# A change to a kernel

A Trainium2 kernel in raw Bass. Each change is traced through the code before it is run; then its result is given, and at the end why.

## The inputs

From the reference program:

~~~python
D_MODEL = 1024
BATCH = 1
SEQ = 512
DEPTH = 2
CTX_LEN = 256
GRID_W = 64
D_MIX = D_MODEL
ML_HEADS = 4
ML_DV = D_MIX // (2 * ML_HEADS)
ML_DK = ML_DV // 2
ML_CHUNK = 64
CONV_W = 5
NA_HEADS = 8
NA_DH = (D_MIX - ML_HEADS * ML_DV) // NA_HEADS
NA_WIN_H = 8
NA_WIN_W = 16
NA_QB = 16
NA_BAND_W = 2 * NA_WIN_W
ROPE_BASE = 10000.0
PEER_HEADS = 8
PEER_NKEYS = 128
PEER_EXPERTS = PEER_NKEYS * PEER_NKEYS
PEER_TOPK = 16
PEER_DKEY = 256
PEER_TB = 128
N_MOD = 6
ML_QK_W = 2 * ML_HEADS * ML_DK
ML_V_W = ML_HEADS * ML_DV
ML_G_W = 4 * ML_HEADS
NA_W = NA_HEADS * NA_DH
D_IN = ML_QK_W + 2 * ML_V_W + ML_G_W + 3 * NA_W
DEEPNORM_ALPHA = (2.0 * DEPTH) ** 0.25
DEEPNORM_BETA = (8.0 * DEPTH) ** -0.25
LN_EPS = 1e-5
kernel_name = 'hybrid_mlstm_natten_peer_dit'
_drawn_inputs = setup_inputs
def setup_inputs(seed: int = 0) -> dict:
    key = jax.random.key(seed)
    ks = jax.random.split(key, 20)
    f32 = jnp.float32
    def nrm(k, shape, scale):
        return scale * jax.random.normal(k, shape, f32)
    L = DEPTH
    gate_base = jnp.repeat(jnp.array([0.0, 3.0, 0.0, 3.0], f32), ML_HEADS)
    return {
        'x': nrm(ks[0], (BATCH, SEQ, D_MODEL), 1.0),
        'c': nrm(ks[1], (BATCH, D_MODEL), 1.0),
        'ctx': nrm(ks[2], (BATCH, CTX_LEN, D_MODEL), 1.0),
        'c_ctx': nrm(ks[3], (D_MODEL,), 1.0),
        'ada_w': nrm(ks[4], (L, D_MODEL, N_MOD * D_MODEL), D_MODEL ** -0.5),
        'ada_b': nrm(ks[5], (L, N_MOD * D_MODEL), 0.02),
        'w_in': nrm(ks[6], (L, D_MODEL, D_IN), D_MODEL ** -0.5),
        'b_gate': gate_base + nrm(ks[7], (L, ML_G_W), 0.1),
        'conv_w': nrm(ks[8], (L, CONV_W, ML_QK_W), CONV_W ** -0.5),
        'ml_norm_w': 1.0 + nrm(ks[9], (L, ML_V_W), 0.1),
        'na_rpb': nrm(ks[10], (L, NA_HEADS, 2 * NA_WIN_H - 1, 2 * NA_WIN_W - 1), 0.1),
        'w_out': nrm(ks[11], (L, D_MIX, D_MODEL), DEEPNORM_BETA * D_MIX ** -0.5),
        'ln1_w': 1.0 + nrm(ks[12], (L, D_MODEL), 0.1),
        'ln1_b': nrm(ks[13], (L, D_MODEL), 0.02),
        'peer_wq': nrm(ks[14], (L, D_MODEL, PEER_HEADS * PEER_DKEY), D_MODEL ** -0.5),
        'peer_keys': nrm(ks[15], (L, PEER_HEADS, 2, PEER_NKEYS, PEER_DKEY // 2), (PEER_DKEY // 2) ** -0.5),
        'peer_up': nrm(ks[16], (L, PEER_EXPERTS, D_MODEL), D_MODEL ** -0.5),
        'peer_down': nrm(ks[17], (L, PEER_EXPERTS, D_MODEL), DEEPNORM_BETA),
        'ln2_w': 1.0 + nrm(ks[18], (L, D_MODEL), 0.1),
        'ln2_b': nrm(ks[19], (L, D_MODEL), 0.02),
    }
def setup_inputs(seed=0):
    import zlib
    import numpy as np
    out = dict(_drawn_inputs(seed))
    spreads = {}
    factors = {'na_rpb': 4.967}
    for name, (base, spread) in spreads.items():
        noise = np.random.default_rng([zlib.crc32(name.encode()), seed]).standard_normal(out[name].shape)
        drawn = base * np.exp(spread * noise) if base else spread * noise
        out[name] = jnp.asarray(drawn.astype(out[name].dtype))
    for name, factor in factors.items():
        out[name] = (out[name] * factor).astype(out[name].dtype)
    return out
~~~

## The kernel

This version passes the check below. Parts that the changes do not touch are left out, as marked.

~~~python
from contextlib import ExitStack
import numpy as np
import concourse.bass as bass
from concourse import mybir
F32 = mybir.dt.float32
U32 = mybir.dt.uint32
BF16 = mybir.dt.bfloat16
ALU = mybir.AluOpType
ACT = mybir.ActivationFunctionType
AX = mybir.AxisListType
P = 128
D = 1024
KD = D // P
L = 2
CTX, SEQ = 256, 512
NT, NCT = (CTX + SEQ) // P, CTX // P
T = CTX + SEQ
GRID_W = 64
ROWS = SEQ // GRID_W
MLH, DV, DK = 4, 128, 64
NAH, DH = 8, 64
QB, BAND, WIN = 16, 32, 16
NBAND = GRID_W // QB
BAND_LO = [min(max(b * QB - WIN // 2, 0), GRID_W - BAND) for b in range(NBAND)]
LOC = ROWS * BAND
N_MOD = 6
SH1, SC1, G1, SH2, SC2, G2 = range(N_MOD)
D_IN = 3088
COL_ML, COL_V, COL_O, COL_G, COL_NQ, COL_NK, COL_NV = 0, 512, 1024, 1536, 1552, 2064, 2576
PH, NKEY, TOPK = 8, 128, 16
# ... lines 31 to 35 left out
RING = 8
EXP_AT, NORM_AT = 11, 14
LEAD = 2
# ... lines 39 to 52 left out
C_ID, C_ROT, C_TRI, C_IOTA, C_KEEP, C_MASK, C_COS, C_SIN, C_END = 0, 128, 256, 512, 528, 528, 1552, 2064, 2576
# ... lines 54 to 78 left out
    def __init__(self, eng, sem, token=None):
        self.eng, self.sem, self.token, self.n = eng, sem, token, 0
# ... lines 81 to 90 left out
    q_ctx = l < L - 1
# ... lines 92 to 118 left out
N_BLK = 21 * P
# ... lines 120 to 128 left out
    return [(0, 1), (1, 2), (2, 3), (3, NT - 1), (NT - 1, NT)] if l < L - 1 else [(0, 1), (1, NT - NCT - 1), (NT - NCT - 1, NT - NCT)]
SETTLE_FIRST = (2, 4, 6, 8, 10)
SETTLE_REST = (1, 3, 5, 7)
# ... lines 132 to 137 stand in the diff
OUT_BANK = (3, 6)
TURN_LAG, VALUES_LAG, KEEP_LAG = 2, 3, 4
# ... lines 140 to 142 left out
def key_chunks(m, tiles):
    return range(m * 2 * PH // tiles, (m + 1) * 2 * PH // tiles)
# ... lines 145 to 156 left out
def build(nc, xin, cT, consts, ada_w, ada_b, w_in, wg, bg, convw, ml_norm_w, bias, w_out, ln1, wqT, keysT,
          updown, ln2, mod_d, negm_d, out):
    with ExitStack() as ctx:
        def sb(name, shape, dt=F32):
            return ctx.enter_context(nc.sbuf_tensor(name, shape, dt))
        X = sb("X", [P, NT, D])
        CN = sb("CN", [P, C_KEEP])
# ... lines 164 to 174 left out
        class Region:
            def __init__(self, at=0):
                self.at = at
            def __call__(self, *shape):
                n = int(np.prod(shape))
                v = arena[:, self.at:self.at + n]
                self.at += n
                assert self.at <= ARENA_W, self.at
                if len(shape) == 2:
                    return v.rearrange("p (a b) -> p a b", a=shape[0])
                if len(shape) == 3:
                    return v.rearrange("p (a b c) -> p a b c", a=shape[0], b=shape[1])
                return v
# ... lines 188 to 204 left out
        mixer_top = r.at
        r = Region(mixer_top)
        uT = r(KD, T)
# ... lines 208 to 210 left out
        wgs = r(KD, 16)
        convs = r(4, 5)
        bgs = r(2)
# ... lines 214 to 225 left out
        li, lf, lnl, cum = [r(T)[0:8, :] for _ in range(4)]
# ... lines 227 to 232 left out
        mixT = r(KD, T)
        mixT_end = r.at
        assert 2 * N_BLK <= mixT_end - mixer_top
        H = r(NT, 512)
# ... lines 237 to 246 left out
        def diagonal(h, i):
            at, step = (wd_at, mixer_top)[h % 2] + at_f(i, i), N_BLK + at_b(i, i) - at_f(i, i)
# ... lines 249 to 255 left out
        masks = r(NBAND, LOC)
        vlat_at = r.at - NBAND * LOC - (NT - NCT) * 512
# ... lines 258 to 276 stand in the diff
        tv = r(2, TOPK)
        ti = r(2, TOPK).bitcast(U32)
        cand = r(256)
        oh = cand
        tt = r(TOPK)
        pos = r(TOPK).bitcast(U32)
        hilo = r(2, TOPK).bitcast(U32)
# ... lines 284 to 312 stand in the diff
            if name not in sems:
                sems[name] = ctx.enter_context(nc.semaphore(name))
            return sems[name]
        barrier = sem("stage_barrier")
        bar_n = {}
        def meet(e, who):
            bar_n[who] = bar_n.get(who, 0) + 1
            e.drain()
            e.sem_inc(barrier, 1)
            e.wait_ge(barrier, 5 * bar_n[who])
            e.sem_inc(sem("stage_passed"), 1)
# ... lines 324 to 335 left out
        BANKS = [7, 8]
        @block.sync
        def _(e):
            e.dma_start(sT[:], cT).then_inc(sem("c_loaded"), 16)
            for g in range(4):
                e.dma_start(adab0[32 * g:32 * g + 32, :], bias_of[0, 0, g:g + 1, :].to_broadcast([32, 512])).then_inc(sem("adab0_loaded"), 16)
            for n in range(KD // 2):
                e.dma_start(adaw[:, n], ada_w[0].rearrange("(k p) n -> p k n", p=P)[:, 2 * n:2 * n + 2, 0:ADA_GROUP]).then_inc(sem(f"adaw_loaded{n}"), 16)
            e.dma_start(CN[:], consts[:, 0:C_KEEP]).then_inc(sem("const_loaded"), 16)
            e.dma_start(X[:], xin.rearrange("(t p) d -> p t d", p=P)).then_inc(sem("x_loaded"), 16)
            e.wait_ge(sem("x_loaded"), 16)
            e.wait_ge(sem("const_loaded"), 16)
            meet(e, "sp")
# ... lines 349 to 355 stand in the diff
                wv = w_in[l].rearrange("(k p) n -> p k n", p=P)
                chunks = [COL_ML + c * P for c in range(4)] + [COL_NQ + c * P for c in range(4)] + [COL_NK + c * P for c in range(4)]
# ... lines 358 to 377 left out
                for b in range(NBAND):
                    for q in range(P // BAND):
                        at = (q % 2) * GRID_W + BAND_LO[b]
# ... lines 381 to 384 left out
                for h in range(MLH):
                    if h >= 2:
                        e.wait_ge(sem("L.decay_ready"), (h - 1) * NT)
                    for d in range(2):
                        e.dma_start(negm[:, h % 2, d, :], negm_d[l, d, h:h + 1, :].to_broadcast([P, T])).then_inc(sem(f"L.negm_loaded{h % 2}"), 16)
                e.dma_start(masks.rearrange("p a b -> p (a b)"), consts[:, C_MASK:C_MASK + NBAND * LOC]).then_inc(sem("L.masks_loaded"), 16)
                for n in range(2 * NBAND):
                    if n == 2:
                        e.wait_ge(sem("L.num_ready"), MLH * (NT - (0 if l < L - 1 else NCT)))
                        e.dma_start(wo[:], w_out[l].rearrange("(k p) n -> p k n", p=P)).then_inc(sem("L.wo_loaded"), 16)
                    if n >= 2:
                        e.wait_ge(sem("L.bias_used"), 4 * (n - 1))
                    e.dma_start(biasb[:, n % 2], bias[l, n // 2][:, 4 * (n % 2):4 * (n % 2) + 4, :]).then_inc(sem(f"L.bias_loaded{n % 2}"), 16)
                meet(e, "sp")
                cnd = 0 if l < L - 1 else 1
                if l == 0:
# ... lines 401 to 421 stand in the diff
                    mod_row(sc2r, 1, SC2, "L.u_rows_changed")
                    mod_row(sh2r, 1, SH2, "L.u_rows_changed")
# ... lines 424 to 433 left out
        def _(e):
            def ada_columns(l, rows):
                for cb in range(4):
                    mm = e.transpose(ps[7][:, cb * P:(cb + 1) * P], rows[:, cb * P:(cb + 1) * P], ident)
# ... lines 438 to 442 left out
                    e.wait_ge(sem("mod_row"), group)
# ... lines 444 to 455 left out
            e.wait_ge(sem("mod_row"), 1)
# ... lines 457 to 460 left out
            for l in range(L):
# ... lines 462 to 468 left out
                for n, (kind, i, part, ev) in enumerate(jobs):
# ... lines 470 to 474 left out
                    bank = ps[n % BANKS[l]]
                    cols = slice(CTX, T) if part == "x" else slice(0, CTX)
                    width = SEQ if part == "x" else CTX
                    if kind == "T":
                        tiles = range(NCT, NT) if part == "x" else range(NCT)
                        for a, t in enumerate(tiles):
                            mm = e.transpose(bank[:, a * P:(a + 1) * P], X[:, t, i * P:(i + 1) * P], ident)
                    elif kind == "G":
# ... lines 483 to 491 stand in the diff
                        for k in range(KD):
                            mm = e.matmul(bank[:, 0:width], wch[:, c % 3, k, :], uT[:, k, cols], start=(k == 0), stop=(k == KD - 1))
                    elif kind == "R":
                        e.wait_ge(sem("L.silu_done"), i + 1)
                        mm = e.matmul(bank[:], rot, ysil[:, i % 2, :], start=True, stop=True)
                    elif kind == "X":
                        e.wait_ge(sem("L.gates_done"), 1)
                        for a, g in enumerate((gF, gB, eF, eB)):
                            for t in range(NT):
                                o = (a * NT + t) * 8
                                mm = e.transpose(bank[:, o:o + 8], g[:, t * P:(t + 1) * P], ident[0:8, 0:8])
                    elif kind in "VO":
# ... lines 504 to 506 left out
                        for k in range(KD):
                            mm = e.matmul(bank[:], uT[:, k, i * P:(i + 1) * P], wtok[:, s, k, :], start=(k == 0), stop=(k == KD - 1))
# ... lines 509 to 518 left out
                            e.wait_ge(sem("mod_row"), ADA_PER_LAYER + 1)
# ... lines 520 to 570 left out
                def values(n):
# ... lines 572 to 576 left out
                    for a in range(first, 4):
                        vt = 2 * b + a if a < 2 else 2 * NBAND + a - 2
                        mm = e.matmul(ps[OUT_BANK[n % 2]][:, 0:P], vband[:, vt, (h // 2) * P:(h // 2 + 1) * P],
                                      probT[:, n % 2, a * P:(a + 1) * P], start=(a == first), stop=(a == 3))
                    mm.then_inc(sem("L.o_mm"), 1)
                def turn_mlstm(k):
# ... lines 583 to 585 left out
                    for h in range(MLH):
                        mm = e.transpose(ps[7][:, h * P:(h + 1) * P], H[:, t0 + k, h * P:(h + 1) * P], ident)
                    mm.then_inc(sem("L.mlT"), 1)
                for n in range(len(att) + VALUES_LAG):
# ... lines 590 to 594 left out
                        values(n - VALUES_LAG)
                    k = mlstm_tile_at(n, 4, NT - t0)
# ... lines 597 to 626 stand in the diff
                        mm = e.transpose(ps[4 + k // 4][:, (k % 4) * P:(k % 4 + 1) * P], u_next[:, k * P:(k + 1) * P], ident)
                    mm.then_inc(sem("L.uT_mm"), 1)
                def key_scores(unit, h, bank, reads):
# ... lines 630 to 642 stand in the diff
                    un = t * PH + h
                    for k in range(TOPK):
# ... lines 645 to 654 stand in the diff
                        turn_u(t + 1)
                    with e.Fori(3, PH - LEAD - 1) as h:
                        unit(t, h, h + LEAD + 1)
                    if more:
                        e.wait_ge(sem("L.uT_ready"), t + 2)
# ... lines 660 to 681 stand in the diff
        @block.scalar
        def _(e):
# ... lines 684 to 688 left out
            for l in range(L):
                q_ctx = l < L - 1
# ... lines 691 to 701 left out
                for n, (kind, i, part, ev) in enumerate(jobs):
                    if ev != "a":
                        continue
                    bank = ps[n % BANKS[l]]
                    width = SEQ if part == "x" else CTX
# ... lines 707 to 712 left out
                    if kind == "T":
                        cnd = 1 if part == "x" else 0
                        ins = e.activation(uT[:, i, tc], bank[:, 0:width], ACT.Identity, scale=mod_scalar(l, SC1, i, cnd),
# ... lines 716 to 723 stand in the diff
                    elif kind == "Q":
                        if part == "x":
                            ins = e.activation(nq[:, i, CTX:T].rearrange("p (b r c) -> p r b c", b=NBAND, r=ROWS),
# ... lines 727 to 779 left out
                for n in range(len(att) + TURN_LAG):
# ... lines 781 to 789 left out
                    if n >= TURN_LAG:
# ... lines 791 to 795 left out
                        e.activation(probT[:, m % 2, a0:512], ps[4 + m % 2][:, a0:512], ACT.Copy).then_inc(sem("L.pT_ready"), 1)
                    k = mlstm_tile_at(n, 5, NT - t0)
                    if k is not None:
                        t = t0 + k
# ... lines 800 to 815 stand in the diff
                    e.wait_ge(sem("L.key_mm"), t * PH)
                    e.sem_inc(sem("act_token"), 1)
                    for j in range(2):
                        ins = e.activation(uTs[:, 4 * j:4 * j + 4, :], ps[4 + j][:, :].rearrange("p (k n) -> p k n", k=4), ACT.Copy)
                    ins.then_inc(sem("L.uT_ready"), 1)
                def gate_exp(un, slot):
                    e.wait_ge(sem("L.route_done"), un + 1)
                    e.sem_inc(sem("act_token"), 1)
                    e.activation(gate_all[:, bass.ds(slot * TOPK, TOPK)], gate_all[:, bass.ds(slot * TOPK, TOPK)], ACT.Exp).then_inc(sem("L.gexp"), 1)
                def root(t):
# ... lines 826 to 844 stand in the diff
                    with e.Fori(PH - LEAD, PH) as h:
                        unit(t, h, more)
                    if not first:
                        e.wait_ge(sem("L.tile_done"), t)
                        e.sem_inc(sem("act_token"), 1)
                    e.wait_ge(sem("L.acc_ready"), t + 1)
                    e.sem_inc(sem("act_token"), 1)
                    for hf in range(2):
                        ins = e.activation(ysb[:, hf * 512:(hf + 1) * 512], ps[hf][:], ACT.Copy)
# ... lines 854 to 865 stand in the diff
                            tile(t, True, False)
                    else:
                        tile(ta, tb < nt, ta == 0)
# ... lines 869 to 872 left out
        def _(e):
            e.memset(epsc[:], EPS).then_inc(sem("eps_set"), 1)
            meet(e, "pool")
            for l in range(L):
                q_ctx = l < L - 1
                if l == 0:
                    for group in range(1, ADA_GROUPS):
                        al, i = group // ADA_PER_LAYER, group % ADA_PER_LAYER
                        if group >= 2:
                            e.wait_ge(sem("mod_row"), group)
                        for g in range(4):
                            e.dma_start(adab1[32 * g:32 * g + 32, :], bias_of[al, i, g:g + 1, :].to_broadcast([32, 512])).then_inc(sem("adab1_loaded"), 16)
# ... lines 885 to 889 left out
                        if i:
                            e.wait_ge(sem("mod_row"), group + 1)
# ... lines 892 to 896 left out
                for n in range(2 * NBAND):
                    e.wait_ge(sem(f"L.bias_loaded{n % 2}"), 16 * (n // 2 + 1))
                    for q in range(4):
# ... lines 900 to 908 stand in the diff
                            e.wait_ge(sem("L.idx_ready"), un * 2 + (k // RING + 1))
# ... lines 910 to 916 stand in the diff
                    reset(e, "pool", "L.")
        @block.vector
        def _(e):
# ... lines 920 to 933 left out
                ins.then_inc(sem("mod_row"), 1)
# ... lines 935 to 942 left out
            for l in range(L):
# ... lines 944 to 1106 left out
                for n in range(len(att) + KEEP_LAG):
# ... lines 1108 to 1120 left out
                    if 1 <= n <= len(att):
# ... lines 1122 to 1126 left out
                        e.tensor_scalar(prob[:, s, a0:512], prob[:, s, a0:512], rinv[:, s:s + 1], None, ALU.mult).then_inc(sem("L.p_ready"), 1)
# ... lines 1128 to 1130 left out
                    if n >= KEEP_LAG:
# ... lines 1132 to 1136 left out
                        if b < NBAND:
                            dst = mixT[o:o + DH, 4 + h // 2, CTX:T].rearrange("p (r w) -> p r w", w=GRID_W)[:, :, b * QB:(b + 1) * QB]
                            src = src.rearrange("p (r c) -> p r c", r=ROWS)
                        else:
# ... lines 1141 to 1150 stand in the diff
                        ins = e.tensor_tensor(w[:, c], ps[2 * (m % 2) + hf][:], g1r[:, cond_of[t], c], ALU.mult)
                    ins.then_inc(sem("L.y_read"), 1)
                    e.wait_ge(sem("L.y_read"), m + 1)
# ... lines 1154 to 1156 left out
                    e.bn_aggr(mv, lns.rearrange("p a b -> p (a b)")).then_inc(sem("L.var1"), 1)
                    e.wait_ge(sem("L.var1"), m + 1)
                    e.wait_ge(sem("L.sd1"), m + 1)
                    ch.link(e.reciprocal(sd[:, 1:2], sd[:, 0:1]))
# ... lines 1161 to 1167 stand in the diff
                    UN = TOPK
                    def route(un, slot, bank=2):
                        e.wait_ge(sem("L.key_mm"), un + 1)
                        e.sem_inc(sem("L.dve_token"), 1)
# ... lines 1172 to 1220 left out
                        e.tensor_scalar(gate_all[:, bass.ds(slot * UN, UN)], tt, tt[:, 0:1], None, ALU.subtract).then_inc(sem("L.route_done"), 1)
                        e.wait_ge(sem("L.route_done"), un + 1)
                        yield
                    def stage_index(slot, half):
                        e.tensor_copy(idx16[:, 8 * half:8 * half + 8], eidx_all[:, bass.ds(slot * UN + 8 * half, 8)]).then_inc(sem("L.idx_ready"), 1)
                    def gate_norm(un, slot):
                        e.wait_ge(sem("L.gexp"), un + 1)
                        e.sem_inc(sem("dve_token"), 1)
                        g = gate_all[:, bass.ds(slot * TOPK, TOPK)]
                        lc.link(e.tensor_reduce(gsum[:, 0:1], g, AX.X, ALU.add))
                        lc.link(e.reciprocal(gsum[:, 1:2], gsum[:, 0:1]))
                        lc.link(e.tensor_scalar(g, g, gsum[:, 1:2], None, ALU.mult))
                    def make_diag(un, k, slot):
                        e.wait_ge(sem("L.act_done"), un * UN + (k + 1))
                        e.wait_ge(sem("L.slot_done"), un * UN + (k - 1 + RING))
                        e.tensor_scalar(diag[:, k % 2, :], ident, acts[:, k:k + 1], gate_all[:, bass.ds(slot * UN + k, 1)], ALU.mult, ALU.mult).then_inc(sem("L.diag_ready"), 1)
                    def unit(t, h, next_slot, own_slot, route_next, more_steps, more_at):
                        un = t * PH + h
                        lc.restart()
# ... lines 1240 to 1246 stand in the diff
                                stage_index(next_slot, k // RING)
                            for _ in range(3):
                                next(steps, None)
                            if k in more_at:
                                next(more_steps, None)
                            if k == EXP_AT:
                                assert next(steps, None) is None
                            if k == NORM_AT and route_next:
                                gate_norm(un + LEAD, h)
                        make_diag(un, TOPK - 1, own_slot)
                    def modulate(t, changed):
# ... lines 1258 to 1260 left out
                        e.sem_inc(sem("dve_token"), 1)
# ... lines 1262 to 1293 left out
                    def tile(t, more, first, late):
                        lc.restart()
                        lc.link(e.tensor_copy(u, u_next))
                        settling = iter(()) if first else settle(t - 1, late)
                        moving = modulate(t + 1, l < L - 1 and not first) if more else iter(())
                        unit(t, 0, PH - 1, PH - LEAD, True, settling, SETTLE_FIRST)
                        unit(t, 1, 0, PH - LEAD + 1, True, settling, SETTLE_REST)
                        unit(t, 2, 1, 0, True, moving, MODULATE_AT)
                        assert next(settling, None) is None and next(moving, None) is None
                        with e.Fori(3, PH - LEAD) as h:
                            unit(t, h, h - 1, h - LEAD, True, iter(()), ())
                        with e.Fori(PH - LEAD, PH) as h:
                            unit(t, h, h - 1, h - LEAD, more, iter(()), ())
                        if not more:
                            lc.restart()
                            for _ in settle(t, l < L - 1):
                                pass
# ... lines 1311 to 1332 stand in the diff
                        else:
                            tile(ta, tb < nt, ta == 0, ta > NCT)
# ... lines 1335 to 1383 left out
~~~

## The check

Each version is built for the chip and then run in the instruction-level simulator with its race detector on. The run must end, and the outputs must be finite and agree with the reference within bounds. A version can fail by a data race, a semaphore race, a deadlock, NaN or inf, wrong values, a read of memory that it has not written, or a refusal by the build. The simulator fills memory that was never written with NaN and refuses most reads of bytes that still belong to an earlier tile. The race detector takes semaphore waits and drains, with what follows from them, as order. Queue order serves between TensorE's matmuls and transposes, except in the row-tile case below; on another engine it does not order a compute instruction's write after an earlier compute instruction's read, whatever the distance. It also counts as data races, when nothing orders them, two engines on one PSUM bank and 32-partition quadrant, reads included; two matmuls from different row tiles of one tiling mode into one bank and quadrant; and two Pool instructions in which different Q7 cores both read or both write the same 16 partitions, the cores being counted from each operand's start partition. A wait on an engine's compute instruction covers its earlier compute instructions. Most reads of SBUF or PSUM bytes last written under another tensor's name are refused, padding included.

## Change 1, to the kernel above

~~~diff
--- before.py
+++ after.py
@@ -132,6 +132,10 @@
 MODULATE_AT = (2, 4)
 SQRT_AT = 13
 KEY_AT = 8
+FOLDS = 4 * PH
+FOLD_AT = (1, 3, 5, 7)
+FOLD_EVAC_AT = (3, 5, 7, 9)
+LATE_KEY_AT = 11
 def attention_jobs(l):
     return [(b, h) for b in range(NBAND + (NCT if l < L - 1 else 0)) for h in range(NAH)]
 SCORE_SLOTS = 3
@@ -258,19 +262,17 @@
         assert proj_top + ADA_GROUP <= vlat_at and vlat_at + (NT - NCT) * 512 <= ARENA_W - 512 - ADA_GROUP
         vlat = Region(vlat_at)(NT - NCT, 512)
         r = Region()
-        wk = r(KD, 2 * PH * NKEY)
-        wk_flat = wk.rearrange("p k n -> p (k n)")
+        wk = r(2 * PH, KD, NKEY)
+        wk_heads = wk.rearrange("p (h f) k n -> p h f k n", f=2)
         sc2r, sh2r = r(D), r(D)
-        keys_at = r.at
-        u = r(D)
+        uTs = r(KD, P)
         u_next = r(D)
-        uTs = r(KD, P)
-        g2r = r(D)
+        zero = r(P)
+        assert r.at <= mixer_top
+        r = Region(mixT_end)
         ln2r = r(2, D)
-        junk = r(D)
-        prod = junk.bitcast(BF16).rearrange("p (a d) -> p a d", a=2)
+        keys = ln2r.rearrange("p a (b n) -> p (a b) n", n=NKEY)
         diag = r(2, P)
-        zero = r(P)
         idx16 = r(TOPK).bitcast(U32)
         sc = r(2, NKEY)
         cand2 = sc.rearrange("p a b -> p (a b)")
@@ -284,29 +286,34 @@
         e1 = r(2, TOPK)
         eidx_all = r(PH * TOPK).bitcast(U32)
         gate_all = r(PH * TOPK)
-        ysb = r(D)
         gsum = r(PH)
         dots = r(TOPK)
         acts = r(TOPK)
         lns2 = r(2, 6)
         mv2 = r(2)
         sd2 = r(2)
-        ring = r(RING, 2 * D)
-        keys = Region(keys_at)(2 * PH, NKEY)
-        assert keys_at + 2 * PH * NKEY <= mixer_top
-        r = Region(mixT_end)
-        ln1r = r(2, D)
-        wq_slots = [r(D)]
         assert r.at <= heads_top
         r = Region(heads_top)
+        wo_at = r.at
         wo = r(KD, D)
         assert r.at <= wd_at + 2 * N_BLK
+        residual_at = r.at
         g1r = r(2, D)
+        ln1r = r(2, D)
         tmp = r(2, D)
-        wq_slots += [r(D), r(D)]
         lns = r(2, 6)
         mv = r(2)
         sd = r(2)
+        u = r(D)
+        r = Region(residual_at)
+        last_slot = r(2 * D)
+        g2r = r(D)
+        junk = r(D)
+        ysb = r(D)
+        prod = junk.bitcast(BF16).rearrange("p (a d) -> p a d", a=2)
+        WO_SLOTS, MIX_SLOTS = KD * D // (2 * D), KD * T // (2 * D)
+        ring = [Region(wo_at + n * 2 * D)(2 * D) for n in range(WO_SLOTS)] + [Region(mixer_top + n * 2 * D)(2 * D) for n in range(MIX_SLOTS)] + [last_slot]
+        assert len(ring) == RING
         ps = [ctx.enter_context(nc.psum_tensor(f"ps{i}", [P, 512], F32)) for i in range(8)]
         sems = {}
         def sem(name):
@@ -349,7 +356,8 @@
             for l in range(L):
                 jobs = proj_jobs(l)
                 e.dma_start(wgs[:], wg[l]).then_inc(sem("L.small_loaded"), 16)
-                e.dma_start(bgs[0:8, :], bg[l]).then_inc(sem("L.small_loaded"), 16)
+                for s in range(4):
+                    e.dma_start(bgs[32 * s:32 * s + 8, :], bg[l]).then_inc(sem("L.small_loaded"), 16)
                 e.dma_start(convs[:], convw[l]).then_inc(sem("L.small_loaded"), 16)
                 e.dma_start(cosr, consts[:, C_COS:C_COS + SEQ]).then_inc(sem("L.rotary_loaded"), 16)
                 e.dma_start(sinr, consts[:, C_SIN:C_SIN + SEQ]).then_inc(sem("L.rotary_loaded"), 16)
@@ -401,21 +409,22 @@
                     e.wait_ge(sem("mod_stored"), 64 * len(STORED_GROUPS))
                 def mod_row(dst, cnd, v, name):
                     e.dma_start(dst, mod_d[l, cnd:cnd + 1, v * D:(v + 1) * D].to_broadcast([P, D])).then_inc(sem(name), 16)
+                def load_head(h):
+                    e.dma_start(wk[:, 2 * h:2 * h + 2].rearrange("p c k n -> p c (k n)"),
+                                wqT[l, 2 * h * P:(2 * h + 2) * P, :].rearrange("(c p) d -> p c d", p=P)).then_inc(sem(f"L.wq_loaded{h}"), 16)
                 mod_row(g1r[:, cnd], cnd, G1, "L.row1_loaded")
+                e.dma_start(ln1r[:].rearrange("p a b -> p (a b)"), ln1[l:l + 1, :].to_broadcast([P, 2 * D])).then_inc(sem("L.row1_loaded"), 16)
+                mod_row(sc2r, cnd, SC2, "L.u_rows_loaded")
+                mod_row(sh2r, cnd, SH2, "L.u_rows_loaded")
                 e.dma_start(keys[:], keysT[l]).then_inc(sem("L.keys_loaded"), 16)
-                for c in range(2 * PH):
-                    if c >= len(wq_slots):
-                        e.wait_ge(sem("L.wk_mm"), 2 * (c - len(wq_slots) + 1))
-                    e.dma_start(wq_slots[c % len(wq_slots)], wqT[l, c * P:(c + 1) * P, :]).then_inc(sem(f"L.wq_loaded{c % len(wq_slots)}"), 16)
-                    if c == 0:
-                        e.dma_start(ln1r[:].rearrange("p a b -> p (a b)"), ln1[l:l + 1, :].to_broadcast([P, 2 * D])).then_inc(sem("L.row1_loaded"), 16)
-                    if c == 2:
-                        if l < L - 1:
-                            mod_row(g1r[:, 1], 1, G1, "L.row1_loaded")
-                        mod_row(sc2r, cnd, SC2, "L.u_rows_loaded")
-                        mod_row(sh2r, cnd, SH2, "L.u_rows_loaded")
-                meet(e, "sp")
+                load_head(0)
+                if l < L - 1:
+                    mod_row(g1r[:, 1], 1, G1, "L.g1_lat_loaded")
+                for h in range(1, PH):
+                    load_head(h)
+                e.wait_ge(sem("L.ln1_done"), 1)
                 mod_row(g2r, cnd, G2, "L.row2_loaded")
+                e.wait_ge(sem("L.wk_mm"), FOLDS)
                 e.dma_start(ln2r[:].rearrange("p a b -> p (a b)"), ln2[l:l + 1, :].to_broadcast([P, 2 * D])).then_inc(sem("L.row2_loaded"), 16)
                 if l < L - 1:
                     e.wait_ge(sem("L.u_ready"), NCT)
@@ -483,9 +492,12 @@
                         if i == 0 and part == "x":
                             e.wait_ge(sem("L.proj_evac_v"), n_t["v"])
                             e.wait_ge(sem("L.proj_evac_a"), n_t["a"])
-                            e.wait_ge(sem("L.small_loaded"), 48)
+                            e.wait_ge(sem("L.small_loaded"), 96)
+                        piece = width // 4
                         for k in range(KD):
-                            mm = e.matmul(bank[0:8, 0:width], wgs[:, k, 8 * i:8 * i + 8], uT[:, k, cols], start=(k == 0), stop=(k == KD - 1))
+                            for s in range(4):
+                                mm = e.matmul(bank[32 * s:32 * s + 8, 0:piece], wgs[:, k, 8 * i:8 * i + 8],
+                                              uT[:, k, cols.start + s * piece:cols.start + (s + 1) * piece], start=(k == 0), stop=(k == KD - 1))
                     elif kind in "MQK":
                         c = i + {"M": 0, "Q": 4, "K": 8}[kind]
                         e.wait_ge(sem(f"L.wch_loaded{c % 3}"), 16 * (c // 3 + 1))
@@ -597,30 +609,31 @@
                     if k is not None:
                         turn_mlstm(k)
                 meet(e, "pe")
-                e.wait_ge(sem("L.wo_loaded"), 16)
-                for t in range(t0, NT):
-                    m = t - t0
-                    if m >= 2:
+                nt = NT - t0
+                def out_half(m, hf):
+                    if m == 0 and hf == 0:
+                        e.wait_ge(sem("L.wo_loaded"), 16)
+                    if m >= 2 and hf == 0:
                         e.wait_ge(sem("L.y_read"), m - 1)
-                    for hf in range(2):
-                        for k in range(KD):
-                            mm = e.matmul(ps[2 * (m % 2) + hf][:], mixT[:, k, t * P:(t + 1) * P], wo[:, k, hf * 512:(hf + 1) * 512],
-                                          start=(k == 0), stop=(k == KD - 1))
-                    mm.then_inc(sem("L.y_ready"), 1)
-                    for c in key_chunks(m, NT - t0):
-                        if c == 0:
-                            e.wait_ge(sem("L.keys_loaded"), 16)
-                        e.wait_ge(sem(f"L.wq_loaded{c % len(wq_slots)}"), 16 * (c // len(wq_slots) + 1))
-                        for j in range(2):
-                            n = 2 * c + j
-                            if n >= 4:
-                                e.wait_ge(sem("L.wk_evac"), n - 3)
-                            for k in range(4):
-                                mm = e.matmul(ps[4 + n % 4][:, k * P:(k + 1) * P], wq_slots[c % len(wq_slots)][:, (4 * j + k) * P:(4 * j + k + 1) * P],
-                                              keys[:, c, :], start=True, stop=True)
-                            mm.then_inc(sem("L.wk_mm"), 1)
-                meet(e, "pe")
-                nt = NT - t0
+                    for k in range(KD):
+                        mm = e.matmul(ps[2 * (m % 2) + hf][:], mixT[:, k, (t0 + m) * P:(t0 + m + 1) * P], wo[:, k, hf * 512:(hf + 1) * 512],
+                                      start=(k == 0), stop=(k == KD - 1))
+                    if hf == 1:
+                        mm.then_inc(sem("L.y_ready"), 1)
+                    if hf == 1 and m == nt - 1:
+                        e.wait_ge(sem("L.y_ready"), nt)
+                        e.sem_inc(sem("L.slot_done"), RING - 1)
+                def fold(h, q):
+                    n, c, j = 4 * h + q, 2 * h + q // 2, q % 2
+                    if n == 0:
+                        e.wait_ge(sem("L.keys_loaded"), 16)
+                    if q == 0:
+                        e.wait_ge(sem(f"L.wq_loaded{h}"), 16)
+                    if n >= 2:
+                        e.wait_ge(sem("L.wk_evac"), n - 1)
+                    for k in range(4):
+                        mm = e.matmul(ps[6 + n % 2][:, k * P:(k + 1) * P], wk[:, c, 4 * j + k, :], keys[:, c, :], start=True, stop=True)
+                    mm.then_inc(sem("L.wk_mm"), 1)
                 def turn_u(t):
                     e.wait_ge(sem("L.u_ready"), t + 1)
                     for k in range(KD):
@@ -630,13 +643,30 @@
                     if reads is not None:
                         e.wait_ge(sem("L.route_read"), reads)
                     for k in range(KD):
-                        mm = e.matmul(bank[:, 0:2 * NKEY], uTs[:, k, :], wk_flat[:, bass.ds(h * (2 * NKEY) + k * (2 * PH * NKEY), 2 * NKEY)],
+                        mm = e.matmul(bank[:, 0:2 * NKEY], uTs[:, k, :], wk_heads[:, bass.ds(h, 1), :, k, :].rearrange("p a f n -> p (a f) n"),
                                       start=(k == 0), stop=(k == KD - 1))
                     mm.then_inc(sem("L.key_mm"), 1)
+                def first_scores(h):
+                    e.wait_ge(sem("L.uT_ready"), 1)
+                    e.wait_ge(sem("L.wk_evac"), 4 * (h + 1))
+                    if h == LEAD:
+                        e.wait_ge(sem("L.y_read"), nt)
+                    key_scores(h, h, ps[4 + h] if h < LEAD else ps[2], None)
+                for x in range(2 * nt):
+                    out_half(x // 2, x % 2)
+                    if x == 3:
+                        turn_u(0)
+                    if 4 <= x < 4 + LEAD + 1:
+                        for q in range(4):
+                            fold(x - 4, q)
+                    if 5 <= x < 5 + LEAD:
+                        first_scores(x - 5)
+                first_scores(LEAD)
+                e.sem_inc(sem("pe_token"), 1)
                 def weigh(n, k):
                     e.wait_ge(sem("L.diag_ready"), n + (k + 1))
                     for hf in range(2):
-                        mm = e.matmul(ps[hf][:], diag[:, k % 2, :], ring[:, k % RING, D + hf * 512:D + (hf + 1) * 512],
+                        mm = e.matmul(ps[hf][:], diag[:, k % 2, :], ring[k % RING][:, D + hf * 512:D + (hf + 1) * 512],
                                       start=False, stop=False, skip_group_check=True)
                     mm.then_inc(sem("L.slot_done"), 1)
                 def unit(t, h, key_head):
@@ -645,10 +675,30 @@
                         if k == KEY_AT and key_head is not None:
                             key_scores(un + LEAD + 1, key_head, ps[2], un + LEAD + 2)
                         weigh(un * TOPK, k)
-                def tile(t, more):
+                def folding_unit(h):
+                    for k in range(TOPK):
+                        if k in FOLD_AT:
+                            fold(h + LEAD + 1, FOLD_AT.index(k))
+                        if k == LATE_KEY_AT:
+                            e.wait_ge(sem("L.wk_evac"), 4 * (h + LEAD + 2))
+                            key_scores(h + LEAD + 1, h + LEAD + 1, ps[2], h + LEAD + 2)
+                        weigh(h * TOPK, k)
+                def tile(t, more, first=False):
                     e.wait_ge(sem("L.acc_free"), t + 1)
                     for hf in range(2):
-                        e.matmul(ps[hf][:], zero, ln2r[:, 0, 0:512], start=True, stop=False, skip_group_check=True)
+                        e.matmul(ps[hf][:], zero, CN[:, 0:512], start=True, stop=False, skip_group_check=True)
+                    if first:
+                        for h in range(3):
+                            folding_unit(h)
+                        turn_u(t + 1)
+                        for h in range(3, PH - LEAD - 1):
+                            folding_unit(h)
+                        e.wait_ge(sem("L.uT_ready"), t + 2)
+                        e.sem_inc(sem("pe_token"), 1)
+                        with e.Fori(PH - LEAD - 1, PH) as h:
+                            unit(t, h, h + (LEAD + 1 - PH))
+                        close(t)
+                        return
                     with e.Fori(0, 3) as h:
                         unit(t, h, h + LEAD + 1)
                     if more:
@@ -660,22 +710,18 @@
                         e.sem_inc(sem("pe_token"), 1)
                     with e.Fori(PH - LEAD - 1, PH) as h:
                         unit(t, h, h + (LEAD + 1 - PH) if more else None)
+                    close(t)
+                def close(t):
                     for hf in range(2):
-                        mm = e.matmul(ps[hf][:], zero, ln2r[:, 0, 0:512], start=False, stop=True, skip_group_check=True)
+                        mm = e.matmul(ps[hf][:], zero, CN[:, 0:512], start=False, stop=True, skip_group_check=True)
                     mm.then_inc(sem("L.acc_ready"), 1)
-                turn_u(0)
-                e.wait_ge(sem("L.uT_ready"), 1)
-                for h in range(LEAD):
-                    key_scores(h, h, ps[2 + h], None)
-                key_scores(LEAD, LEAD, ps[2], LEAD + 1)
-                e.wait_ge(sem("L.row2_loaded"), 32)
                 e.wait_ge(sem("L.zero_set"), 1)
                 for ta, tb in tile_spans(l):
                     if tb - ta > 1:
                         with e.Fori(ta, tb) as t:
                             tile(t, True)
                     else:
-                        tile(ta, tb < nt)
+                        tile(ta, tb < nt, ta == 0)
                 if l < L - 1:
                     meet(e, "pe")
                     reset(e, "pe", "L.")
@@ -716,8 +762,10 @@
                                            bias=mod_scalar(l, SH1, i, cnd))
                     elif kind == "G":
                         if i == 0 and part == "x":
-                            e.wait_ge(sem("L.small_loaded"), 48)
-                        ins = e.activation((li, lf)[i][:, tc], bank[0:8, 0:width], ACT.Identity, bias=bgs[0:8, i:i + 1])
+                            e.wait_ge(sem("L.small_loaded"), 96)
+                        piece = width // 4
+                        for s in range(4):
+                            ins = e.activation((li, lf)[i][:, tc.start + s * piece:tc.start + (s + 1) * piece], bank[32 * s:32 * s + 8, 0:piece], ACT.Identity, bias=bgs[32 * s:32 * s + 8, i:i + 1])
                     elif kind == "M":
                         at = 262 if part == "x" else 2
                         ins = e.activation(raw[:, i % 2, at:at + width], bank[:, 0:width], ACT.Copy)
@@ -800,16 +848,14 @@
                         e.wait_ge(sem("L.mlT"), k + 1)
                         e.activation(mixT[:, 0:MLH, t * P:(t + 1) * P], ps[7][:, :].rearrange("p (h t) -> p h t", h=MLH), ACT.Copy).then_inc(sem("L.mlT_evac"), 1)
                 meet(e, "act")
-                for t in range(t0, NT):
-                    e.wait_ge(sem("L.var1"), t - t0 + 1)
+                nt = NT - t0
+                def root_first(m):
+                    e.wait_ge(sem("L.var1"), m + 1)
                     e.activation(sd[:, 0:1], mv[:, 1:2], ACT.Sqrt, bias=epsc[:, 0:1]).then_inc(sem("L.sd1"), 1)
-                    for c in key_chunks(t - t0, NT - t0):
-                        for j in range(2):
-                            n = 2 * c + j
-                            e.wait_ge(sem("L.wk_mm"), n + 1)
-                            e.activation(wk[:, 4 * j:4 * j + 4, c * NKEY:(c + 1) * NKEY], ps[4 + n % 4][:, :].rearrange("p (k n) -> p k n", k=4), ACT.Copy).then_inc(sem("L.wk_evac"), 1)
-                meet(e, "act")
-                nt = NT - t0
+                def fold_out(h, q):
+                    n, c, j = 4 * h + q, 2 * h + q // 2, q % 2
+                    e.wait_ge(sem("L.wk_mm"), n + 1)
+                    e.activation(wk[:, c, 4 * j:4 * j + 4, :], ps[6 + n % 2][:, :].rearrange("p (k n) -> p k n", k=4), ACT.Copy).then_inc(sem("L.wk_evac"), 1)
                 def keep_uT(t):
                     e.wait_ge(sem("L.uT_mm"), t + 1)
                     e.sem_inc(sem("act_token"), 1)
@@ -826,19 +872,25 @@
                     e.wait_ge(sem("L.var2"), t + 1)
                     e.sem_inc(sem("act_token"), 1)
                     e.activation(sd2[:, 0:1], mv2[:, 1:2], ACT.Sqrt, bias=epsc[:, 0:1]).then_inc(sem("L.sd2"), 1)
-                def unit(t, h, route, settled=None):
+                def unit(t, h, route, settled=None, folded=None):
                     un = t * PH + h
                     for k in range(TOPK):
                         e.wait_ge(sem("L.dot_done"), un * TOPK + (k + 1))
                         e.activation(acts[:, k:k + 1], dots[:, k:k + 1], ACT.Gelu_apprx_tanh).then_inc(sem("L.act_done"), 1)
+                        if folded is not None and k in FOLD_EVAC_AT:
+                            fold_out(folded, FOLD_EVAC_AT.index(k))
                         if k == EXP_AT and route:
                             gate_exp(un + LEAD, h)
                         if k == SQRT_AT and settled is not None:
                             root(settled)
                 def tile(t, more, first):
-                    unit(t, 0, True, None if first else t - 1)
-                    with e.Fori(1, PH - LEAD - 1) as h:
-                        unit(t, h, True)
+                    if first:
+                        for h in range(PH - LEAD - 1):
+                            unit(t, h, True, None, h + LEAD + 1)
+                    else:
+                        unit(t, 0, True, t - 1)
+                        with e.Fori(1, PH - LEAD - 1) as h:
+                            unit(t, h, True)
                     if more:
                         keep_uT(t + 1)
                     unit(t, PH - LEAD - 1, True)
@@ -854,12 +906,21 @@
                     ins.then_inc(sem("L.acc_free"), 1)
                     if not more:
                         root(t)
+                root_first(0)
+                root_first(1)
                 e.wait_ge(sem("L.uT_mm"), 1)
                 for j in range(2):
                     ins = e.activation(uTs[:, 4 * j:4 * j + 4, :], ps[4 + j][:, :].rearrange("p (k n) -> p k n", k=4), ACT.Copy)
                 ins.then_inc(sem("L.uT_ready"), 1)
+                for h in range(LEAD + 1):
+                    for q in range(4):
+                        fold_out(h, q)
+                    if h == 0:
+                        root_first(2)
                 for h in range(LEAD):
                     gate_exp(h, PH - LEAD + h)
+                for m in range(3, nt):
+                    root_first(m)
                 for ta, tb in tile_spans(l):
                     if tb - ta > 1:
                         with e.Fori(ta, tb) as t:
@@ -900,9 +961,7 @@
                         ins = e.tensor_tensor(biasb[:, n % 2, q, :], biasb[:, n % 2, q, :], masks[:, n // 2, :], ALU.add)
                     ins.then_inc(sem("L.bias_ready"), 1)
                 meet(e, "pool")
-                meet(e, "pool")
                 nt = NT - (0 if q_ctx else NCT)
-                e.sem_inc(sem("L.slot_done"), RING)
                 with e.Fori(0, nt * PH) as un:
                     for k in range(TOPK):
                         if k % RING == 0:
@@ -910,7 +969,7 @@
                             e.sem_inc(sem("pool_token"), 1)
                         e.wait_ge(sem("L.slot_done"), un * TOPK + (k + 1))
                         e.sem_inc(sem("pool_token"), 1)
-                        e.indirect_dma_start(ring[:, k % RING, :], None, updown,
+                        e.indirect_dma_start(ring[k % RING], None, updown,
                                              bass.IndirectOffsetOnAxis(ap=idx16[:, k:k + 1], axis=0)).then_inc(sem(f"rows{k % RING}"), 16)
                 if l < L - 1:
                     meet(e, "pool")
@@ -1141,10 +1200,13 @@
                             dst = mixT[o:o + DH, 4 + h // 2, (b - NBAND) * P:(b - NBAND + 1) * P]
                         e.tensor_copy(dst, src).then_inc(sem("L.o_att"), 1)
                 meet(e, "dve")
-                e.wait_ge(sem("L.row1_loaded"), 48 if q_ctx else 32)
-                for t in range(t0, NT):
-                    m = t - t0
+                def residual_norm(m):
+                    t = t0 + m
                     w = tmp[:, m % 2, :]
+                    if m == 0:
+                        e.wait_ge(sem("L.row1_loaded"), 32)
+                    if q_ctx and t == NCT:
+                        e.wait_ge(sem("L.g1_lat_loaded"), 16)
                     e.wait_ge(sem("L.y_ready"), m + 1)
                     for hf in range(2):
                         c = slice(hf * 512, (hf + 1) * 512)
@@ -1161,7 +1223,6 @@
                     ch.link(e.tensor_scalar(w, w, mv[:, 0:1], sd[:, 1:2], ALU.subtract, ALU.mult))
                     ch.link(e.tensor_tensor(w, w, ln1r[:, 0, :], ALU.mult))
                     ch.link(e.tensor_tensor(X[:, t, :], w, ln1r[:, 1, :], ALU.add))
-                meet(e, "dve")
                 if True:
                     nt = NT - t0
                     u_before = 0 if l == 0 else PH * NT
@@ -1240,7 +1301,7 @@
                         steps = route(un + LEAD, h) if route_next else iter(())
                         for k in range(TOPK):
                             e.wait_ge(sem(f"rows{k % RING}"), un * 32 + (32 * u_before + 16 * (k // RING + 1)))
-                            e.tensor_tensor_reduce(prod[:, k % 2, :], ring[:, k % RING, 0:D], u, 1.0, 0.0, ALU.mult, ALU.add, dots[:, k:k + 1]).then_inc(sem("L.dot_done"), 1)
+                            e.tensor_tensor_reduce(prod[:, k % 2, :], ring[k % RING][:, 0:D], u, 1.0, 0.0, ALU.mult, ALU.add, dots[:, k:k + 1]).then_inc(sem("L.dot_done"), 1)
                             if k >= 1:
                                 make_diag(un, k - 1, own_slot)
                             if k % RING == RING - 1:
@@ -1311,22 +1372,31 @@
                     e.memset(zero, 0.0).then_inc(sem("L.zero_set"), 1)
                     e.sem_inc(sem("L.route_read"), 1)
                     e.sem_inc(sem("L.acc_free"), 1)
+                    residual_norm(0)
                     e.wait_ge(sem("L.u_rows_loaded"), 32)
                     lc.restart()
                     lc.link(e.tensor_tensor(u_next, X[:, t0, :], sc2r, ALU.mult))
                     e.tensor_tensor(u_next, u_next, sh2r, ALU.add).then_inc(sem("L.u_ready"), 1)
                     e.wait_ge(sem("L.u_ready"), 1)
+                    residual_norm(1)
+                    residual_norm(2)
                     for h in range(LEAD):
                         lc.restart()
-                        for _ in route(h, PH - LEAD + h, 2 + h % 2):
+                        for _ in route(h, PH - LEAD + h, 4 + h):
                             pass
                         if h == 0:
                             stage_index(PH - LEAD, 0)
                             stage_index(PH - LEAD, 1)
+                    residual_norm(3)
                     for h in range(LEAD):
                         gate_norm(h, PH - LEAD + h)
-                    e.wait_ge(sem("L.row2_loaded"), 32)
+                    for m in range(4, nt):
+                        residual_norm(m)
+                    e.sem_inc(sem("L.ln1_done"), 1)
+                    e.sem_inc(sem("L.slot_done"), 1)
                     for ta, tb in tile_spans(l):
+                        if ta == 1:
+                            e.wait_ge(sem("L.row2_loaded"), 32)
                         if tb - ta > 1:
                             with e.Fori(ta, tb) as t:
                                 tile(t, True, False, ta > NCT)
~~~

### Trace

1. Hunks in order.
- Constants: `FOLDS`=32, `FOLD_AT`, `FOLD_EVAC_AT`, `LATE_KEY_AT`.
- Layout: `wk` becomes [16,8,128]. `keys` aliases `ln2r`. `ring` becomes a list of eight slots over `wo`, `mixT` and `g1r`. `g2r`, `junk` and `ysb` lie over `ln1r` and `tmp`.
- SP: `bgs` is loaded four times; heads go straight into `wk`; new `L.g1_lat_loaded`, `L.ln1_done`, and a wait on `L.wk_mm`; one meet is gone.
- PE: gate matmuls in four column groups; `out_half`, `fold` and `first_scores` interleaved; banks 0-3, 6/7, 4/5 and 2; `slot_done` += 7; `folding_unit`.
- ACT: gate evacuation in four pieces, `root_first`, `fold_out`, folds inside units of the first tile.
- Pool: one meet and the `slot_done` += 8 removed.
- DVE: `residual_norm` interleaved, routes from banks 4 and 5, `ln1_done`, `slot_done` += 1, later `row2_loaded` wait.

2. Gates. `bank[32 * s:32 * s + 8, 0:piece]` gives piece 128 (x) or 64 (ctx). Does each `start` clear another group's bits? The groups lie in different quadrants, and the Trainium skill's PSUM page clears only the bank × written quadrants, so they are independent. Loads on `L.small_loaded`: 16+64+16 = 96, and both printed waits say 96. Any DVE wait on it lies in left-out lines.

3. Layout sums. `wk` 16384, `sc2r`/`sh2r` to 18432, `uTs` 19456, `u_next` 20480, `zero` 20608 words, with an assert against `mixer_top`, whose value is left out. Ring: `wo` 8192/2048 = 4 slots, `mixT` 6144/2048 = 3, `last_slot` 1; total 8 = `RING`. `last_slot` covers `g1r` exactly, `g2r` and `junk` cover `ln1r`, `ysb` covers `tmp[0]`, and `u` lies beyond `sd`.

4. Is `ln1r` still being read when `g2r` is loaded? `ln1_done` is a bare `sem_inc`, which does not itself wait for completion. The preceding operation is `ch.link(e.tensor_tensor(X[:, t, :], w, ln1r[:, 1, :], ALU.add))`. The instruction is emitted before `link` runs, so any wait of `link` follows it, but its body is left out. Dependent chains such as `reciprocal` after `tensor_reduce` rely on that wait. On that reading `g2r`, `junk` and `ysb` are safe.

5. `keys` over `ln2r`: the `ln2` load waits `L.wk_mm` ≥ 32. Folds: 12 before the tiles and 20 in units 0..4, total 32. The zero matmuls now read `CN[:, 0:512]`, which is loaded, 528 wide and multiplied by `zero`. Closed.

6. Folding in place: `fold` reads `wk[:, c, 4j+k]`, and `fold_out` writes the same half after `wk_mm` ≥ n+1. Bank 6+n%2 is reused after `wk_evac` ≥ n-1, the evacuation of n-2. `key_scores` reads f with stride 1024 and n contiguous, 256 columns, the same values as before. The operand has more dimensions than the output but the same element count.

7. PSUM before the tiles. `turn_u(0)` writes 4/5 at x=3. `first_scores(0)` writes 4 at x=5 after `uT_ready` ≥ 1, so ACT has read both banks. `first_scores(1)` uses 5. `first_scores(2)` uses 2 after `y_read` ≥ nt. This wait also protects banks 0/1 from the tile's opening matmul, despite `acc_free` being raised early. The next score on bank 2 waits `route_read` ≥ 4: the initial 1 plus routes 0, 1, 2. Closed.

8. Is there a cycle in the prologue? PE x=0..3 needs nothing late. `turn_u(0)` needs DVE norm 0, which needs y_ready 1 and ACT `root_first(0)`. ACT then wants var1=2, supplied by norm 1 after y_ready 2. PE x=4 needs y_read 1. ACT `root_first(2)` wants var1=3, from y_ready 3 at x=5, issued before fold(1). Routes 0/1 use scores at x=5/6. For nt=6, x=10 wants y_read 4, from `residual_norm(3)` after the routes. Its sd1=4 comes after ACT's two `gate_exp`, whose `route_done` is already given. No cycle.

9. First tile. PE k=5 folds n=14 and wants evac 13, given by ACT after k=3. PE k=7 wants 14, after ACT k=5. PE k=11 wants 16, after ACT k=9, which needs dot 10; slot 1 is refilled at `slot_done` ≥ 10, that is, two weighs. Middle unit h=2 is the same with head 5, and the last folding unit h=4 folds head 7. `keep_uT(1)` needs `key_mm` ≥ 8 = 3+5. No cycle. DVE waits `row2_loaded` at ta=1, and the load follows fold 32 in tile 0.

10. `L.slot_done`. Formerly Pool itself raised it by 8 before anything else. Now PE does `e.wait_ge(sem("L.y_ready"), nt)` then `e.sem_inc(sem("L.slot_done"), RING - 1)`, and DVE does `e.sem_inc(sem("L.slot_done"), 1)`. Are these ordered? DVE's increment follows `residual_norm(nt-1)`, which waits `y_ready` ≥ nt. That comes from the last matmul, not from PE's later `sem_inc`. The other DVE waits before it (`key_mm` 1 and 2 through the routes, `gexp` 2, `sd1`) rest on PE work at x=5 and 6, ahead of x=2·nt-1. No printed wait puts PE's +7 before DVE's +1, nor the reverse.

11. Values seen by Pool at un=0: k=0 waits ≥ 1, k=6 waits ≥ 7, k=7 waits ≥ 8. For 8 both are needed. For 2..7 PE's 7 is needed. For ≥ 1 either PE's +7 or DVE's +1 suffices. Pool reaches this wait after `idx_ready` ≥ 1, raised early by `stage_index`, so neither increment is ordered before the wait. One wait can therefore be met by different unordered increments.

12. Does this harm data? With DVE's +1 alone, `y_ready` = nt is already known, so `wo` slot 0 is free. With PE's +7 likewise. Slot 7 needs the full 8; no weigh can supply it, since `diag_ready` comes after DVE's increment. `make_diag` at k=0 waits ≥ 7 with DVE's own 1 already issued, so it needs PE's 7. The bytes are safe; the semaphore rule is what is exposed.

13. Meets: each of the five engines loses exactly one, so the barrier counts of 5 stay matched. `g1_lat_loaded` is waited at t == `NCT` in layer 0 only, where it is loaded.

14. Weighing. Data order, values, banks and progress close on the printed lines. The one defect is the first Pool wait on `L.slot_done`, reachable by two engines' unordered increments in both layers. Whether the detector reports it when timing makes PE's +7 come much earlier remains less certain. The forecast is a semaphore race at that wait.

Verdict before the run: it fails with a semaphore race (chance of passing: 42 in 100).

### Result

The version failed with a semaphore race.

~~~text
SemaphoreRace: DVE (I-13171) increments semaphore 184:L.slot_done from 7 to 8 and is not ordered after Pool (I-11272)'s wait for it >= 1, which can be met by PE (I-2330) (incremented it to 7) and also by this update: on hardware the wait may pass after either.
~~~

## Trying a fix

Steps 10 and 11 found it: Pool's wait for `L.slot_done` >= 1 can be met by PE's 7 or by DVE's 1 (7 to 8 in this run). DVE must wait for PE's 7 first; slot 7 still needs DVE's own increment.

~~~diff
--- before.py
+++ after.py
@@ -1394,4 +1394,5 @@
                         residual_norm(m)
                     e.sem_inc(sem("L.ln1_done"), 1)
+                    e.wait_ge(sem("L.slot_done"), RING - 1)
                     e.sem_inc(sem("L.slot_done"), 1)
                     for ta, tb in tile_spans(l):
~~~

Only PE's 7 can now meet Pool's waits for 1 to 7, and DVE's 1 is ordered after it; weighs follow DVE through `L.diag_ready`. PE raises the 7 right after its last output matmul, which DVE already awaits, so no cycle forms. Totals stay at 8. The remaining risk is another fault that this first message hid, such as a data race in the reused memory or a late semaphore count. Chance of passing: 77 in 100.

The patched version passed the check.

The pass confirms that ordering DVE's increment after PE's removes the race, and the check found no second fault behind it; the patched version was not run on a chip. The patch cures the fault. It gives up little: DVE's credit alone can no longer release slot 0, and DVE must see PE's seven before it goes on, although its last norm already needs the matmuls just before them. The split of the credit stays.

## Why change 1 failed

For a wait for at least a count, an increment that the wait did not count is safe when it is ordered after the wait, or after the increments that the wait counted; it races when it is ordered after neither and can meet the wait in place of one that the wait counted. Before the change Pool seeded the whole credit with `e.sem_inc(sem("L.slot_done"), RING)` ahead of its own waits on that semaphore. By the code the ambiguity was harmless to the data, as step 12 finds; that was not run on a chip.

The trace in hindsight. Steps 10 and 11 decided it. Recounted, the thresholds 1, 2 to 7 and 8 hold. So do 32 = 12 + 20 folds, the 96 of the printed waits on `L.small_loaded` and the first `make_diag` wait of 7. Step 14 is right in naming the first Pool wait as the one defect: DVE's 1 alone cannot meet the waits for 2 to 7, for which PE's 7 is needed; the run stopped at the first, and the patch orders DVE's increment for all of them. Step 4 rested on the left-out body of `link`, and step 3 left the value of `mixer_top` open. Step 14's doubt, whether the detector reports the wait when PE's increment comes earlier, is settled: in the run PE's came first and the detector still objected. That run stopped at the race and does not settle step 4; the patched version keeps the layout and the `ln1_done` increment, and it passed.

To carry over. When a semaphore's initial credit is split between two engines, check for each of the consumer's waits, from the lowest threshold up, whether it can be met without one of the increments. If so, and if that increment can meet the wait in place of one that the wait counted, order that increment after the ones that the wait counted or after the wait, or give each condition its own semaphore.
